# A change to a kernel

A Trainium2 kernel in raw Bass. Each change is traced through the code before it is run; then its result is given, and at the end why.

## The inputs

From the reference program:

~~~python
D_MODEL = 2048
BATCH = 1
SEQ = 256
DEPTH = 1
N_HEADS_MLA = 8
Q_LORA = 512
KV_LORA = 256
MLA_NOPE = 128
MLA_ROPE = 64
MLA_V = 128
MLA_QK = MLA_NOPE + MLA_ROPE
DIL_GROUPS = ((128, 1), (512, 4), (2048, 16))
N_DIL_GROUPS = len(DIL_GROUPS)
N_HEADS_DIL = 8
DIL_HEAD = 128
DIL_ROT = DIL_HEAD // 4
ROPE_THETA = 500000.0
D_FF = 5632
PLE_DIM = 256
EPS = 1e-6
Q_BLOCK = 128
NEG = -1e30
OFF_CQ = 0
OFF_CKV = OFF_CQ + Q_LORA
OFF_KR = OFF_CKV + KV_LORA
OFF_DIL = OFF_KR + MLA_ROPE
DIL_QKV = N_DIL_GROUPS * 3 * N_HEADS_DIL * DIL_HEAD
OFF_GATE = OFF_DIL + DIL_QKV
N_BRANCH = 2
D_IN = OFF_GATE + N_BRANCH * D_MODEL
kernel_name = "hybrid_mla_dilated_gated_macaron"
_drawn_inputs = setup_inputs
def setup_inputs(seed: int = 0) -> dict:
    key = jax.random.key(seed)
    ks = jax.random.split(key, 32)
    f32 = jnp.float32
    def nrm(k, shape, fan):
        return jax.random.normal(k, shape, f32) * fan ** -0.5
    def gain(k, shape):
        return 1.0 + 0.1 * jax.random.normal(k, shape, f32)
    Dp = DEPTH
    return {
        "x": jax.random.normal(ks[0], (BATCH, SEQ, D_MODEL), f32),
        "p": jax.random.normal(ks[1], (DEPTH, BATCH, SEQ, PLE_DIM), f32),
        "positions": jnp.arange(SEQ, dtype=jnp.int32)[None, :]
        + jax.random.randint(ks[2], (BATCH, 1), 0, 4096, dtype=jnp.int32),
        "g_ffn1": gain(ks[3], (Dp, D_MODEL)),
        "w1_gate": nrm(ks[4], (Dp, D_MODEL, D_FF), D_MODEL),
        "w1_up": nrm(ks[5], (Dp, D_MODEL, D_FF), D_MODEL),
        "w1_down": nrm(ks[6], (Dp, D_FF, D_MODEL), D_FF),
        "g_mix": gain(ks[7], (Dp, D_MODEL)),
        "w_in": nrm(ks[8], (Dp, D_MODEL, D_IN), D_MODEL),
        "g_cq": gain(ks[9], (Dp, Q_LORA)),
        "w_uq": nrm(ks[10], (Dp, Q_LORA, N_HEADS_MLA * MLA_QK), Q_LORA),
        "g_ckv": gain(ks[11], (Dp, KV_LORA)),
        "w_ukv": nrm(ks[12], (Dp, KV_LORA, N_HEADS_MLA * (MLA_NOPE + MLA_V)), KV_LORA),
        "g_q_mla": gain(ks[13], (Dp, MLA_QK)),
        "g_k_mla": gain(ks[14], (Dp, MLA_QK)),
        "g_q_dil": gain(ks[15], (Dp, N_DIL_GROUPS, DIL_HEAD)),
        "g_k_dil": gain(ks[16], (Dp, N_DIL_GROUPS, DIL_HEAD)),
        "w_br_mla": nrm(ks[17], (Dp, N_HEADS_MLA * MLA_V, D_MODEL), N_HEADS_MLA * MLA_V),
        "w_br_dil": nrm(ks[18], (Dp, N_HEADS_DIL * DIL_HEAD, D_MODEL), N_HEADS_DIL * DIL_HEAD),
        "w_o": nrm(ks[19], (Dp, D_MODEL, D_MODEL), D_MODEL),
        "g_ffn2": gain(ks[20], (Dp, D_MODEL)),
        "w2_gate": nrm(ks[21], (Dp, D_MODEL, D_FF), D_MODEL),
        "w2_up": nrm(ks[22], (Dp, D_MODEL, D_FF), D_MODEL),
        "w2_down": nrm(ks[23], (Dp, D_FF, D_MODEL), D_FF),
        "g_ple": gain(ks[24], (Dp, D_MODEL)),
        "w_ple_gate": nrm(ks[25], (Dp, D_MODEL, D_MODEL), D_MODEL),
        "w_ple_proj": nrm(ks[26], (Dp, PLE_DIM, D_MODEL), PLE_DIM),
    }
def setup_inputs(seed=0):
    import zlib
    import numpy as np
    out = dict(_drawn_inputs(seed))
    spreads = {}
    factors = {'g_cq': 6.361,
     'g_ckv': 4.235,
     'g_q_mla': 6.081,
     'g_k_mla': 6.695,
     'g_q_dil': 6.84,
     'g_k_dil': 7.211,
     'g_ple': 37.093,
     'g_ffn2': 3.411}
    for name, (base, spread) in spreads.items():
        noise = np.random.default_rng([zlib.crc32(name.encode()), seed]).standard_normal(out[name].shape)
        drawn = base * np.exp(spread * noise) if base else spread * noise
        out[name] = __import__('jax').numpy.asarray(drawn.astype(out[name].dtype))
    for name, factor in factors.items():
        out[name] = (out[name] * factor).astype(out[name].dtype)
    return out
~~~

## The kernel

This version passes the check below. Parts that the changes do not touch are left out, as marked.

~~~python
from contextlib import ExitStack
import concourse.bass as bass
from concourse import mybir
ALU = mybir.AluOpType
ACT = mybir.ActivationFunctionType
AX_X = mybir.AxisListType.X
F32 = mybir.dt.float32
F32R = mybir.dt.float32r
BF16 = mybir.dt.bfloat16
I32 = mybir.dt.int32
U16 = mybir.dt.uint16
ds = bass.ds
P = 128
BANK = 512
SLOTS = 4
UNIT = 1024
EPS = 1e-6
PRIMED = 1
# ... lines 19 to 36 left out
def hybrid_layer(nc, out, x, p, positions, g_ffn1, w1_gate, w1_up, w1_down, g_mix, w_in, g_cq, w_uq,
# ... lines 38 to 40 left out
    _, S, D = x.shape
    FF = w1_gate.shape[2]
    PLE = p.shape[3]
    LQ, LKV = g_cq.shape[1], g_ckv.shape[1]
    QK = g_q_mla.shape[1]
    GROUPS, HD = g_q_dil.shape[1:]
    NOPE = HD
# ... lines 48 to 53 left out
    T, KD, KF = S // P, D // P, FF // P
# ... lines 55 to 57 left out
    NG = LQ // P + LKV // P
    FFN_TURNS, FFN_BODY = FF // BANK, 2 * KD // 2
# ... lines 60 to 72 left out
    with ExitStack() as ctx:
# ... lines 74 to 77 left out
        ps = ctx.enter_context(nc.psum_tensor("ps", [P, 8, BANK], F32))
# ... lines 79 to 81 left out
        ident = sb("ident", [P, P])
        ones, early = sb("ones", [P, P]), sb("early", [P, 1])
        gcol = sb("gcol", [P, 4 * KD + NG + 2])
# ... lines 85 to 90 left out
        KB = 1024
# ... lines 92 to 96 left out
        res = whole("res", 0, [P, T, D])
        hT = whole("hT", 16 * KB, [P, KD, 2, S], F32R)
        hTh, hTl = hT[:, :, 0, :], hT[:, :, 1, :]
        raw = whole("raw", 48 * KB, [P, SLOTS, UNIT])
        wh = whole("wh", 64 * KB, [P, SLOTS, UNIT], F32R)
        wl = whole("wl", 80 * KB, [P, SLOTS, UNIT], F32R)
# ... lines 103 to 112 left out
        sums, ends = at("sums", 12 * KB, [P, 4, BANK]), at("ends", 20 * KB, [P, 4, BANK])
# ... lines 114 to 128 left out
        grow_1, grow_rest = at("grow_1", 16 * KB, [KD, P]), at("grow_rest", 17 * KB, [3 * KD + NG + 2, P])
# ... lines 130 to 169 left out
        raw_in = [sem(f"raw_in{j}") for j in range(SLOTS)]
        hi_ready, lo_ready = sem("hi_ready"), sem("lo_ready")
        unit_done, first_hi = sem("unit_done"), sem("first_hi")
        x_first, x_in = sem("x_first"), [sem(f"x_in{j}") for j in range(4)]
        ident_in, row1_in, rows_in, consts_in, gains_in, p_in = (
            sem(n) for n in ("ident_in", "row1_in", "rows_in", "consts_in", "gains_in", "p_in"))
        ones_ready, gains_turned, gcol_ready, angles_ready, tables_ready = (
            sem(n) for n in ("ones_ready", "gains_turned", "gcol_ready", "angles_ready", "tables_ready"))
        ss_ready, var_ready, dev_ready, inv_ready = (sem(n) for n in ("ss_ready", "var_ready", "dev_ready", "inv_ready"))
        turned, tr_hi, tr_lo = sem("turned"), sem("tr_hi"), sem("tr_lo")
        sig_ready, am_ready, a_raw, ah_ready, a_ready = (
            sem(n) for n in ("sig_ready", "am_ready", "a_raw", "ah_ready", "a_ready"))
        forms_raw, forms_hi, forms_ready, sums_ready, TH_ready, TL_ready, fast_done, p1_out, g1_free, ends_ready, ups_out, a_forms_raw, a_forms_hi, a_forms_ready, g1_out = (
# ... lines 183 to 185 left out
        res_ready = sem("res_ready")
# ... lines 187 to 206 left out
        dve_step = sem("dve_step")
# ... lines 208 to 214 left out
        FAST_TURNS, FAST_PAIRS = range(1, FFN_TURNS - 1), (1, 3, 5)
# ... lines 216 to 222 left out
        def fasts(f, m, index=0):
# ... lines 224 to 227 left out
        def fasts_merge(n):
            i, v = divmod(n - U_MERGE, MERGE_BODY)
            return FFN_FASTS + (i - 1) * len(MERGE_PAIRS) + MERGE_PAIRS.index(v // 2)
# ... lines 231 to 234 left out
        def fasts_down(r, half, i):
            return (r // 2) * FASTS + TURN_FASTS + half * len(DOWN_PAIRS) + DOWN_PAIRS.index(DOWN_ORDER[i // 2])
        def down_forms(r, c):
            return [(r // 2 * len(DOWN_PAIRS) + q, q, p) for q, p in enumerate(DOWN_PAIRS) if p // 2 == c]
        CHUNK_HIGHS = (4, 5, 6, 8, 9, 10, 12, 13)
        LATE_FORMS, LATE_HIGHS, LATE_RESTS = (0, 6, 14), (2, 8, 16), (5, 10, 18)
        def left_blocks(K, k):
# ... lines 242 to 247 stand in the diff
        LAST = [(0, 0, BANK, 4), (0, BANK, UNIT, 5), (1, 0, BANK, 6), (1, BANK, BANK + S, 7), (1, BANK + S, UNIT, 0)]
        PAIRS = [r * KD // 2 + (NG // 2 if r >= 2 else 0) for r in range(4)]
        C_PAIRS = PAIRS[1] + KD // 2
        block = ctx.enter_context(nc.Block())
        @block.sync
        def _(sp):
            def wide(n, j, w, k, c0, width=UNIT, waits=1):
                sp.wait_ge(lo_ready, n + waits - SLOTS)
                sp.dma_start(raw[:, j % SLOTS, 0:width], w[0, k * P:(k + 1) * P, ds(c0, width)])\
                  .then_inc(raw_in[j % SLOTS], 16)
            def square(n, j, w, k, c0, waits=1):
                if waits and not (isinstance(n, int) and n < SLOTS):
                    sp.wait_ge(lo_ready, n + waits - SLOTS)
                sp.dma_start(raw[:, j % SLOTS, :].rearrange("p (k c) -> p k c", k=2),
                             w[0, k * P:(k + 2) * P, ds(c0, BANK)].rearrange("(k p) c -> p k c", p=P))\
                  .then_inc(raw_in[j % SLOTS], 16)
            def load_x(quarter, c0=0, c1=BANK):
                landed = x_first if c1 == S else x_in[quarter]
                c0, c1 = quarter * BANK + c0, quarter * BANK + c1
                sp.dma_start(res[:, :, c0:c1], x[0, :, c0:c1].rearrange("(t p) c -> p t c", p=P))\
                  .then_inc(landed, 16)
            def load_gains():
                r0 = 0
                for g in (g_mix, g_ffn2, g_ple, g_cq, g_ckv, g_q_mla[:, 0:NOPE], g_k_mla[:, 0:NOPE]):
                    n = g.shape[1] // P
                    sp.dma_start(grow_rest[r0:r0 + n, :], g[0].rearrange("(k p) -> k p", p=P)).then_inc(rows_in, 16)
# ... lines 274 to 285 left out
                for t in range(T):
                    sp.dma_start_transpose(planes_T[:, :, :, t * P:(t + 1) * P].rearrange("p b k s -> p (b k) s"),
                                           src[:, t, :, :].rearrange("p b c -> p (b c)")).then_inc(landed, 16)
# ... lines 289 to 299 stand in the diff
                        if m and v == (FFN_BODY - 3 if m in FAST_TURNS else 10):
# ... lines 301 to 307 stand in the diff
                for half in range(2):
                    for i in range(KF):
                        if half == 0 and i == 9:
                            sp.wait_ge(planes_ready, (f + 1) * FFN_TURNS)
                            turn_planes(planes, planes_in)
                        n, k, c0 = u0 + half * KF + i, place_in(KF, i), half * UNIT
# ... lines 314 to 322 left out
            def projection(u0, c0, after=-1):
# ... lines 324 to 382 left out
            for t in range(T):
                sp.wait_ge(res_ready, PRIMED + 12 + t + 1)
                sp.dma_start(out[0, t * P:(t + 1) * P, 0:UNIT], res[:, t, 0:UNIT]).then_inc(out_done, 16)
# ... lines 386 to 391 left out
        def _(pool):
            for s in (a_ready, res_ready, dil_T, dil_ready, m_ready, mprod_ready):
                pool.sem_inc(s, PRIMED)
            pool.memset(ones[:, :], 1.0).then_inc(ones_ready, 1)
        @block.tensor
        def _(pe):
            def wide_tile(j, t, k, hi, lo, b0, width, K):
# ... lines 399 to 401 left out
                for a, w, first, last in ((xh, wh, k == 0, False), (xh, wl, False, False), (xl, wh, False, k == K - 1)):
                    for m, (c, e) in enumerate(cols):
                        mm = pe.matmul(ps[:, b0 + 2 * t + m, 0:e - c], a, w[:, s, c:e], start=first, stop=last)
                return mm
            def wide_unit(n, j, k, hi, lo, b0, width, K, second=None):
                pe.wait_ge(lo_ready, n + 1)
                for t in range(T):
                    if t and second:
                        second()
                    mm = wide_tile(j, t, k, hi, lo, b0, width, K)
                mm.then_inc(unit_done, 1)
            def square_unit(n, j, k, hi, lo, b0, K):
                pe.wait_ge(lo_ready, n + 1)
                s = j % SLOTS
                for t in range(T):
                    for kk in range(2):
                        xh, xl = (a[:, k + kk, t * P:(t + 1) * P] for a in (hi, lo))
                        c = slice(kk * BANK, (kk + 1) * BANK)
                        first, last = k + kk == 0, k + kk == K - 1
                        pe.matmul(ps[:, b0 + t, :], xh, wh[:, s, c], start=first, stop=False)
# ... lines 422 to 448 stand in the diff
                        for t in range(T):
                            mm = pe.transpose(ps[:, b0 + n, s * S + t * P:s * S + (t + 1) * P],
                                              src[:, t, (2 * p + s) * P:(2 * p + s + 1) * P], ident[:, :])
# ... lines 452 to 483 stand in the diff
                last_of_turns(u0, f)
            def last_of_turns(u0, f):
                m = FFN_TURNS - 1
                pe.wait_ge(g1_free, (f + 1) * len(FAST_TURNS))
                for j in range(FFN_BODY):
                    if j == 4:
                        pe.wait_ge(ends_ready, 2 * (f + 1) * len(FAST_TURNS))
# ... lines 491 to 504 stand in the diff
                    if p in FAST_PAIRS:
                        q = FAST_PAIRS.index(p)
                        forms = [(FH[:, a, q, :], FL[:, a, q, :]) for a in range(4)]
                        fast_pair(u + 2 * p, 2 * p, p, hTh, hTl, forms, TH, TL, q == 0, q == len(FAST_PAIRS) - 1,
                                  b0, b0 + 2, b0 + 1, b1, fasts(f, m, q))
                    else:
                        square_unit(u + 2 * p, 2 * p, 2 * p, hTh, hTl, b0, KD)
                        square_unit(u + 2 * p + 1, 2 * p + 1, 2 * p, hTh, hTl, b0 + 2, KD)
            def fast_pair(n, j, p, hi, lo, forms, sum_hi, sum_lo, first, last, b0, c12, c21, b1, count):
# ... lines 514 to 525 left out
                pe.wait_ge(lo_ready, n + 1)
                product(b0, block(kb, 0), weights(s, 1), False, False)
                product(b1, block(ka, 0), weights(s, 0), first, last).then_inc(unit_done, 1)
                pe.wait_ge(lo_ready, n + 2)
# ... lines 530 to 536 left out
            def down(u0, hi, lo, K, r, ready, blocks):
                chunks = 0
                for half in range(2):
                    for i in range(K):
                        k = place_in(K, i)
                        if half == 0 and k // 4 >= chunks:
                            chunks = k // 4 + 1
                            pe.wait_ge(ready, PRIMED + blocks + chunks)
                        if half == 1 and i == 0 and K == KF:
                            pe.wait_ge(g1_out, r - 1 + 1)
                        if half == 1 and i == (39 if K == KF else 6):
                            pe.wait_ge(res_ready, PRIMED + 4 * (r - 1) + 2)
# ... lines 549 to 554 left out
                        elif i % 2 == 0:
                            p, q = k // 2, DOWN_PAIRS.index(k // 2)
                            if q == 0 and half == 0:
                                pe.wait_ge(am_ready, (r // 2 + 1) * T * FFN_TURNS)
                            if q == 0 and half == 1:
                                pe.wait_ge(res_ready, PRIMED + 4 * (r - 1) + 2)
# ... lines 561 to 566 left out
            def score(first, u, scores, bank):
# ... lines 568 to 570 left out
                for c, keys, parts in scores(h, t):
                    for m, (q, k) in enumerate(parts):
                        mm = pe.matmul(flat[:, bank * BANK + c:bank * BANK + c + keys], q, k,
                                       start=(m == 0), stop=(m == len(parts) - 1))
                mm.then_inc(score_done, 1)
            def attention(first, scores, values, n_keys, prob, pT, score_bank, turned_bank, out_bank, between):
                def output(u):
# ... lines 578 to 582 left out
                    for m in range(n):
                        mm = pe.matmul(ps[:, out_bank + u % 2, 0:P], values(h, t, m), pT[:, m * P:(m + 1) * P],
                                       start=(m == 0), stop=(m == n - 1))
                    mm.then_inc(pv_done, 1)
                for u, (h, t) in enumerate(items):
# ... lines 588 to 592 left out
                    for m in range(n_keys * (t + 1)):
                        mm = pe.transpose(flat[:, turned_bank * BANK + m * P:turned_bank * BANK + (m + 1) * P],
                                          prob[:, u % 2, m * P:(m + 1) * P], ident[:, :])
                    mm.then_inc(prob_turned, 1)
                    if u:
                        output(u - 1)
                    between(u)
                output(len(items) - 1)
            pe.wait_ge(ones_ready, 1)
            for _ in range(WARM):
# ... lines 603 to 609 stand in the diff
                pe.matmul(ps[:, 3, 0:P], ones[:, :], ones[:, :], start=True, stop=True)
            gate_up(U_GU1, 0)
            pe.wait_ge(sig_ready, T * FFN_TURNS)
            down(U_DOWN1, aTh, aTl, KF, 1, a_ready, 0)
            for k in range(KD):
                entry(1, k)
                if k % 2 == 0:
                    pe.wait_ge(tr_lo, 2 * PAIRS[1] + k + 2)
                wide_unit(U_LAT + k, k, k, hTh, hTl, 0, LAT, KD)
            for k in range(KD):
                if k == 0:
                    pe.wait_ge(tr_lo, 2 * PAIRS[1] + KD)
                if k == 6:
                    pe.wait_ge(lat_ready, 1)
                    turn(c_tok, range(NG // 2), 0)
                wide_unit(U_V0 + k, k, k, hTh, hTl, 4, UNIT, KD)
            pe.wait_ge(tr_lo, 2 * C_PAIRS + NG)
# ... lines 627 to 638 left out
            def turn_heads(heads):
                for h in heads:
# ... lines 641 to 643 left out
                    for t in range(T):
                        mm = pe.transpose(ps[:, b, S + t * P:S + (t + 1) * P], kv_tok[:, t, c0:c0 + NOPE], ident[:, :])
                    mm.then_inc(mla_turned, 1)
# ... lines 647 to 653 left out
            for k in range(KD):
                if k == 10:
# ... lines 656 to 658 left out
                    for a in range(2):
                        for h2 in range(H // 2):
                            for t in range(T):
                                c0 = (h2 % 2) * S + t * P
                                mm = pe.transpose(ps[:, 4 + 2 * a + h2 // 2, c0:c0 + P],
                                                  rh[:, t, a, 2 * h2:2 * h2 + 2, :].rearrange("p h c -> p (h c)"),
                                                  ident[:, :])
                        mm.then_inc(mla_turned, 1)
# ... lines 667 to 766 left out
            for h in range(2):
                if h:
                    pe.wait_ge(psig_ready, 2)
                for k in range(KD):
                    if h == 0:
# ... lines 772 to 774 left out
                        if k == 10:
                            pe.wait_ge(p_in, 16)
                            pe.wait_ge(tr_lo, 2 * PAIRS[3] + KD)
                            for t in range(T):
                                for c in range(PLE // P):
                                    mm = pe.transpose(ps[:, 5, c * S + t * P:c * S + (t + 1) * P],
                                                      p_tok[:, t, c * P:(c + 1) * P], ident[:, :])
                            mm.then_inc(p_turned, 1)
# ... lines 783 to 792 left out
            pe.wait_ge(lo_ready, UNITS)
            for t, c0, c1, b in LAST:
# ... lines 795 to 797 left out
                for k in range(PLE // P):
                    s, ph, pl = (j + k) % SLOTS, pTh[:, k, t * P:(t + 1) * P], pTl[:, k, t * P:(t + 1) * P]
                    for m, (a, w) in enumerate(((ph, wh), (ph, wl), (pl, wh))):
                        mm = pe.matmul(o, a, w[:, s, c0:c1], start=(k + m == 0),
                                       stop=(k == PLE // P - 1 and m == 2))
                mm.then_inc(last_done, 1)
        @block.scalar
        def _(act):
            act.dma_start(ident[:, :], identity).then_inc(ident_in, 16)
# ... lines 807 to 809 left out
            def split(n, j):
                first = isinstance(n, int) and n < SLOTS
                act.wait_ge(raw_in[j % SLOTS], ((n - j % SLOTS) * (16 // SLOTS) + 16) if not isinstance(n, int)
                            else 16 * (n // SLOTS + 1))
                if not first:
                    act.wait_ge(unit_done, n - (SLOTS - 1))
                act.activation(wh[:, j % SLOTS, :], raw[:, j % SLOTS, :], ACT.Copy).then_inc(hi_ready, 1)
# ... lines 817 to 821 left out
            def high(dst, g0, before, pairs, b0):
                for n, p in enumerate(pairs):
                    act.wait_ge(turned, before + p + 1)
                    for s in range(2):
                        k = 2 * p + s
                        act.activation(dst[:, k, :], ps[:, b0 + n, s * S:(s + 1) * S], ACT.Copy,
                                       scale=gcol[:, g0 + k:g0 + k + 1]).then_inc(tr_hi, 1)
            LEFT, RIGHT = range(KD // 4), range(KD // 4, KD // 2)
            def squares(r, half):
                for t in range(T):
                    if r == 0:
                        act.wait_ge(x_in[2 * half + 1], 16)
                        act.wait_ge(x_in[2 * half], 16)
                        act.wait_ge(x_first, 16)
                    else:
                        act.wait_ge(res_ready, PRIMED + 4 * (r - 1) + 2 * half + t + 1)
                    if 4 * r + 2 * half + t:
                        act.wait_ge(ss_ready, 4 * r + 2 * half + t)
                    c = 2 * half + t
# ... lines 841 to 853 stand in the diff
                    m, v = divmod(n, FFN_BODY)
                    target = n + SLOTS
                    if fast(target) and target % 2:
                        half_split(u0 + target, target)
                        sums_high(fasts(f, target // FFN_BODY, FAST_PAIRS.index(target % FFN_BODY // 2)), sums, TH)
                    else:
# ... lines 860 to 868 stand in the diff
                    if m in FAST_TURNS:
                        if v == 2 * FAST_PAIRS[-1] + 1:
                            act.wait_ge(fast_done, fasts(f, m + 1))
                            act.activation(ends[:, 0, :], ps[:, free_bank(m + 1), :], ACT.Copy).then_inc(p1_out, 1)
                        if v == 4:
                            halves_apart(f, m - 1)
                        if v == FFN_BODY - 3:
                            halves_together(f, m - 1)
                        if v == FFN_BODY - 1:
# ... lines 878 to 890 stand in the diff
                            halves_together(f, m - 1)
                        if m and v in CHUNK_HIGHS:
                            chunk_high(f, CHUNK_HIGHS.index(v))
            def half_split(n, j):
                s = j % SLOTS
                act.wait_ge(raw_in[s], 16 * (n // SLOTS + 1))
                act.wait_ge(unit_done, n - (SLOTS - 1))
                act.activation(wh[:, s, BANK:UNIT], raw[:, s, BANK:UNIT], ACT.Copy).then_inc(hi_ready, 1)
            def sums_high(count, src, dst):
                for a in range(2):
# ... lines 901 to 903 left out
                    act.activation(dst[:, 2 * a:2 * a + 2, :], src[:, 2 * a:2 * a + 2, :], ACT.Copy).then_inc(TH_ready, 1)
            def silu(f, m, gates):
                if f + m:
                    act.wait_ge(am_ready, T * (f * FFN_TURNS + m))
                for t in range(T):
                    act.activation(sg[:, t, :], gates[t], ACT.Silu, scale=inv[:, t:t + 1]).then_inc(sig_ready, 1)
            def halves_apart(f, i):
                act.wait_ge(am_ready, T * (f * FFN_TURNS + i + 1))
                act.activation(planes[:, :, 0, :], gs_16[:, :, :, 0], ACT.Copy)
                act.activation(planes[:, :, 1, :], gs_16[:, :, :, 1], ACT.Copy).then_inc(planes_ready, 1)
            def halves_together(f, i):
                act.wait_ge(planes_in, 16 * T * (f * FFN_TURNS + i + 1))
                act.activation(aR_16[:, 4 * i:4 * i + 4, :, 0], planes_T[:, 0, :, :], ACT.Copy)
                act.activation(aR_16[:, 4 * i:4 * i + 4, :, 1], planes_T[:, 1, :, :], ACT.Copy).then_inc(a_raw, 1)
            def chunk_high(f, i):
                act.wait_ge(a_raw, f * FFN_TURNS + i + 1)
                for count, q, p in down_forms(2 * f + 1, i):
                    act.wait_ge(a_forms_raw, count + 1)
                    act.activation(FH_d[q][:, :, :], forms_d[q][:, :, :], ACT.Copy).then_inc(a_forms_hi, 1)
                act.activation(aTh[:, 4 * i:4 * i + 4, :], aR[:, 4 * i:4 * i + 4, :], ACT.Copy).then_inc(ah_ready, 1)
# ... lines 924 to 930 left out
            def merged_turned(i, step):
                if step == 0:
                    act.wait_ge(m_sum, i + 1)
                    act.activation(planes_m[:, :, 0, :], gs_16[:, :, :, 0], ACT.Copy)
                    act.activation(planes_m[:, :, 1, :], gs_16[:, :, :, 1], ACT.Copy).then_inc(m_planes_ready, 1)
                if step == 1:
                    act.wait_ge(m_planes_in, 16 * T * (i + 1))
                    act.activation(mR_16[:, 4 * i:4 * i + 4, :, 0], planes_T[:, 0, :, :], ACT.Copy)
                    act.activation(mR_16[:, 4 * i:4 * i + 4, :, 1], planes_T[:, 1, :, :], ACT.Copy).then_inc(m_raw, 1)
                if step == 2:
                    act.wait_ge(m_raw, i + 1)
                    act.activation(mTh[:, 4 * i:4 * i + 4, :], mR[:, 4 * i:4 * i + 4, :], ACT.Copy).then_inc(mh_ready, 1)
# ... lines 943 to 988 left out
            def attention(first, prob, pT, oh, n_keys, scale, turned_bank, out_bank, between):
                def out_high(u):
                    h, t = items[u]
                    act.wait_ge(pv_done, first + u + 1)
                    act.activation(oh[:, h, t * P:(t + 1) * P], ps[:, out_bank + u % 2, 0:P], ACT.Copy)\
                       .then_inc(o_hi, 1)
                for u, (h, t) in enumerate(items):
# ... lines 996 to 1000 left out
                    act.activation(pT[:, 0:n], banks(turned_bank, n), ACT.Copy).then_inc(pT_ready, 1)
# ... lines 1002 to 1004 left out
                        out_high(u - 1)
                out_high(len(items) - 1)
                between(len(items) - 1)
# ... lines 1008 to 1021 stand in the diff
                    n = k // 2 - 1
                    act.wait_ge(angles_ready, n + 1)
                    act.activation((sin, cos)[n % 2][:, n // 2, :], turns[:, :], ACT.Sin).then_inc(tables_ready, 1)
            down(U_DOWN1, KF, 1, lambda k: last_a(0, k), tables)
            for k in range(KD):
                ahead(U_LAT + k, k)
                entry(1, k)
            act.wait_ge(inv_ready, 2)
            for t in range(T):
                act.activation(c_tok[:, t, :], banks(2 * t, LAT), ACT.Copy, scale=inv[:, t:t + 1]).then_inc(lat_tok, 1)
# ... lines 1032 to 1045 left out
            for h in range(2):
                for k in range(LQ // P):
                    ahead(U_UQ + h * (LQ // P) + k, k)
                act.activation(q_tok[:, 0, h * HQ:(h + 1) * HQ], banks(4 * h, HQ), ACT.Copy).then_inc(uq_tok, 1)
            for h in range(2):
# ... lines 1051 to 1054 left out
                act.activation(kv_tok[:, 0, h * HK:(h + 1) * HK], banks(4 * h, HK), ACT.Copy).then_inc(ukv_tok, 1)
# ... lines 1056 to 1168 left out
            for i in range(1, MERGE_TURNS):
                for v in range(MERGE_BODY):
# ... lines 1171 to 1179 left out
                    if v == 2 * MERGE_PAIRS[-1] + 1:
                        act.wait_ge(fast_done, fasts_merge(n) + 1)
                        act.wait_ge(mprod_ready, PRIMED + 2 * i)
                        act.activation(ends_m[:, 0, :], ps[:, 4, :], ACT.Copy).then_inc(m_p1_out, 1)
# ... lines 1184 to 1196 left out
            for h in range(2):
                for k in range(KD + PLE // P):
# ... lines 1199 to 1202 left out
                    if h == 0 and k == 10:
                        act.wait_ge(p_turned, 1)
                        act.activation(pTh[:, :, :], ps[:, 5, :].rearrange("p (k s) -> p k s", s=S), ACT.Copy).then_inc(p_hi, 1)
                    if k == KD - 1:
# ... lines 1207 to 1209 left out
                        for t in range(T):
                            if h:
                                act.wait_ge(res_ready, PRIMED + 12 + t + 1)
# ... lines 1213 to 1216 left out
        def _(dve):
            chain = Chain(dve, dve_step)
            def split(n, j):
                dve.wait_ge(hi_ready, n + 1)
                dve.tensor_tensor(wl[:, j % SLOTS, :], raw[:, j % SLOTS, :], wh[:, j % SLOTS, :].bitcast(F32),
                                  ALU.subtract).then_inc(lo_ready, 1)
            def ahead(n, j):
                split(n + SLOTS, j)
# ... lines 1225 to 1230 left out
            def rest(dst, hi, g0, before, pairs, b0):
                for n, p in enumerate(pairs):
                    dve.wait_ge(tr_hi, 2 * (before + p) + 2)
                    for s in range(2):
                        k = 2 * p + s
                        dve.scalar_tensor_tensor(out=dst[:, k, :], in0=ps[:, b0 + n, s * S:(s + 1) * S],
                                                 scalar=gcol[:, g0 + k:g0 + k + 1], in1=hi[:, k, :].bitcast(F32),
# ... lines 1238 to 1246 stand in the diff
                    rsqrt(var, dev, inv, nwt, dev_ready, r + 1).then_inc(inv_ready, 1)
                    dve.wait_ge(inv_ready, r + 1)
            def gate_up(u0, f):
                for n in range(FFN_TURNS * FFN_BODY):
                    m, v = divmod(n, FFN_BODY)
                    target = n + SLOTS
                    if m in FAST_TURNS and v == FFN_BODY - 1:
                        turn_ends(u0 + n + 1, m, f * len(FAST_TURNS))
                    if fast(target) and target % 2:
                        half_split(u0 + target, target)
                        sums_rest(fasts(f, target // FFN_BODY, FAST_PAIRS.index(target % FFN_BODY // 2)), sums, TH, TL)
                    else:
                        ahead(u0 + n, n)
                    if fast(target) and target % 2 == 0:
                        sums_of(u0 + target + 1, target % SLOTS,
                                fasts(f, target // FFN_BODY, FAST_PAIRS.index(target % FFN_BODY // 2)), sums, TL_ready, 2)
# ... lines 1263 to 1268 left out
                    if m in FAST_TURNS and v == 2 * FAST_PAIRS[-1] + 1:
                        first_ends(f, m)
                    if m not in FAST_TURNS:
                        if m and v == FFN_BODY - 1:
                            dve.wait_ge(unit_done, u0 + n + 1)
                            finish_block(f, m, [ps[:, 4 + t, :] for t in range(T)])
                        if m and v - 1 in CHUNK_HIGHS:
                            chunk_rest(f, CHUNK_HIGHS.index(v - 1))
                        if m and v + 1 in CHUNK_HIGHS:
                            chunk_forms(f, CHUNK_HIGHS.index(v + 1))
            def make_forms(f, step):
                hi, lo = (hT[:, 0:3 * KD // 4, a, :].rearrange("p (q k) s -> p q k s", k=4)[:, :, 2:4, :].bitcast(F32)
                          for a in range(2))
                A11, A12 = (whole_x[:, :, k, 0:P] for k in range(2))
# ... lines 1283 to 1288 stand in the diff
                    dve.tensor_tensor(S3, A11, A21, ALU.subtract)
                if step == 2:
                    chain(dve.tensor_tensor(S2, S1, A11, ALU.subtract))
                if step == 3:
# ... lines 1293 to 1297 left out
            def half_split(n, j):
                s = j % SLOTS
                dve.wait_ge(hi_ready, n + 1)
                dve.tensor_tensor(wl[:, s, BANK:UNIT], raw[:, s, BANK:UNIT], wh[:, s, BANK:UNIT].bitcast(F32),
                                  ALU.subtract).then_inc(lo_ready, 1)
            def sums_of(n, s, count, dst, free, halves):
                if count:
                    dve.wait_ge(free, halves * count)
                dve.wait_ge(raw_in[s + 1], 16 * (n // SLOTS + 1))
# ... lines 1307 to 1311 left out
                dve.tensor_tensor(dst[:, 3, :], raw[:, s, BANK:UNIT], dst[:, 2, :], ALU.subtract).then_inc(sums_ready, 1)
# ... lines 1313 to 1317 left out
            def first_ends(f, m):
                b1 = free_bank(m + 1)
                dve.wait_ge(p1_out, f * len(FAST_TURNS) + m)
# ... lines 1321 to 1323 left out
                dve.tensor_tensor(ends[:, 3, :], ps[:, b1 + 3, :], ends[:, 1, :], ALU.add).then_inc(g1_free, 1)
            def turn_ends(units, m, ends_before):
# ... lines 1326 to 1328 left out
                for a in range(2):
                    dve.tensor_tensor(ends[:, 2 * a:2 * a + 2, :], ps[:, b0 + 2 * a:b0 + 2 * a + 2, :],
                                      ends[:, 2 * a:2 * a + 2, :], ALU.add).then_inc(ends_ready, 1)
            def finish_block(f, m, ups):
                if f + m:
                    dve.wait_ge(a_raw, f * FFN_TURNS + m)
                if m in FAST_TURNS:
                    dve.wait_ge(ends_ready, 2 * (f * len(FAST_TURNS) + m))
                if m == 0:
                    dve.wait_ge(ups_out, f + 1)
                for t in range(T):
                    dve.wait_ge(sig_ready, T * (f * FFN_TURNS + m) + t + 1)
                    dve.scalar_tensor_tensor(out=gs[:, t, :], in0=ups[t], scalar=inv[:, t:t + 1], in1=sg[:, t, :],
                                             op0=ALU.mult, op1=ALU.mult).then_inc(am_ready, 1)
            def chunk_forms(f, i):
                for count, q, p in down_forms(2 * f + 1, i):
                    dve.wait_ge(a_raw, f * FFN_TURNS + i + 1)
# ... lines 1346 to 1389 left out
            def down(u0, K, r, factor, last_turn, meanwhile=None):
                for half in range(2):
                    for k in range(K):
                        if k == K - 1:
                            dve.wait_ge(unit_done, u0 + half * K + K)
                            for t in range(T):
                                part = res[:, t, half * UNIT:(half + 1) * UNIT]
                                dve.scalar_tensor_tensor(out=part, in0=banks(4 * half + 2 * t, UNIT), scalar=factor,
                                                         in1=part, op0=ALU.mult, op1=ALU.add).then_inc(res_ready, 1)
# ... lines 1399 to 1444 left out
            def attention(first, prob, masks, ol, oh, n_keys, scale, score_bank, out_bank, between):
# ... lines 1446 to 1454 left out
                    if u + 1 < len(items):
                        norm(first, u + 1, prob, n_keys)
                    if u >= 2:
                        out_rest(u - 2)
# ... lines 1459 to 1467 stand in the diff
                    dve.wait_ge(consts_in, 16 * 2)
                    chain(dve.tensor_copy(pos_f[:, :], pos_i[:, :]))
                if k in (1, 3, 5, 7):
                    n = k // 2
                    t, quarter = n // 2, (n % 2) * 0.25
# ... lines 1473 to 1477 left out
                    chain(dve.tensor_scalar(turns[:, :], angle[:, :], 0.15915494309189535, quarter, ALU.mult, ALU.add))
# ... lines 1479 to 1482 left out
                    chain(dve.tensor_scalar(angle[:, :], angle[:, :], quarter * 6.283185307179586, PI_DOWN,
# ... lines 1484 to 1738 left out
    P, NEG, THETA = 128, -1e30, 500000.0
# ... lines 1740 to 1768 left out
~~~

## The check

Each version is built for the chip and then run in the instruction-level simulator with its race detector on. The run must end, and the outputs must be finite and agree with the reference within bounds. A version can fail by a data race, a semaphore race, a deadlock, NaN or inf, wrong values, a read of memory that it has not written, or a refusal by the build. The simulator fills memory that was never written with NaN and refuses most reads of bytes that still belong to an earlier tile.

## Change 1, to the kernel above

~~~diff
--- before.py
+++ after.py
@@ -242,6 +242,9 @@
             if K == KF:
                 return {39: (0,), 40: (1, 2), 41: (3,)}.get(k, ())
             return {6: (0,), 8: (1,), 10: (2,), 12: (3,)}.get(k, ())
+        X_TURNS = ((1, 0, (1,)), (4, 1, (2, 3)), (7, 2, (4, 5)), (10, 3, (6, 7)))
+        def x_pairs(j):
+            return [p for u, quarter, pairs in X_TURNS if u > 1 and u - 1 == j for p in pairs]
         def free_bank(m):
             return 0 if m % 2 else 4
         items = [(h, t) for h in range(H) for t in range(T)]
@@ -289,11 +292,11 @@
             def gate_up(u0, w_gate, w_up, f):
                 for m in range(FFN_TURNS):
                     for v in range(FFN_BODY):
-                        if f == 0 and m == 0 and v == 1:
+                        if f == 0 and m == 0 and v == 2:
                             load_x(0, S, BANK)
-                        if f == 0 and m == 0 and v in (2, 3, 4):
-                            load_x(v - 1)
-                        if f == 0 and m == 0 and v == 4:
+                        if f == 0 and m == 0 and v in (4, 6, 9):
+                            load_x(1 + (4, 6, 9).index(v))
+                        if f == 0 and m == 0 and v == 10:
                             load_gains()
                         if f == 0 and m == 1 and v == 0:
                             load_tables()
@@ -301,7 +304,7 @@
                             sp.wait_ge(planes_ready, f * FFN_TURNS + m)
                             turn_planes(planes, planes_in)
                         n = m * FFN_BODY + v
-                        p, w = (v // 2, (w_gate, w_up)[v % 2]) if m in FAST_TURNS else (v % 8, (w_gate, w_up)[v // 8])
+                        p, w = (v // 2, (w_gate, w_up)[v % 2]) if m in FAST_TURNS or f + m == 0 else (v % 8, (w_gate, w_up)[v // 8])
                         before = n - SLOTS
                         square(u0 + n, v, w, 2 * p, m * BANK, 2 if before >= 0 and fast(before) and before % 2 == 0 else 1)
             def down(u0, w, f):
@@ -422,27 +425,28 @@
                         pe.matmul(ps[:, b0 + t, :], xh, wl[:, s, c], start=False, stop=False)
                         mm = pe.matmul(ps[:, b0 + t, :], xl, wh[:, s, c], start=False, stop=last)
                 mm.then_inc(unit_done, 1)
-            def first_unit(j):
-                for kk in range(2):
-                    if j == 0 and kk == 0:
+            def first_unit():
+                for k in range(2):
+                    if k == 0:
                         pe.wait_ge(first_hi, 1)
                     else:
-                        pe.wait_ge(hi_ready, j + 1)
-                    k = 2 * j + kk
+                        pe.wait_ge(hi_ready, 1)
                     for t in range(T):
                         for a in (hTh, hTl):
-                            pe.matmul(ps[:, t, :], a[:, k, t * P:(t + 1) * P], wh[:, j, kk * BANK:(kk + 1) * BANK],
+                            pe.matmul(ps[:, 4 + t, :], a[:, k, t * P:(t + 1) * P], wh[:, 0, k * BANK:(k + 1) * BANK],
                                       start=(k == 0 and a is hTh), stop=False)
-                    if j == kk:
-                        pe.wait_ge(x_in[j], 16)
-                        turn(res, (LEFT[1:2], LEFT[2:4])[j], 5 + j)
-                pe.wait_ge(lo_ready, j + 1)
-                for kk in range(2):
-                    k = 2 * j + kk
+                pe.wait_ge(lo_ready, 1)
+                for k in range(2):
                     for t in range(T):
-                        mm = pe.matmul(ps[:, t, :], hTh[:, k, t * P:(t + 1) * P], wl[:, j, kk * BANK:(kk + 1) * BANK],
+                        mm = pe.matmul(ps[:, 4 + t, :], hTh[:, k, t * P:(t + 1) * P], wl[:, 0, k * BANK:(k + 1) * BANK],
                                        start=False, stop=False)
                 mm.then_inc(unit_done, 1)
+            def turn_x(v):
+                for u, quarter, pairs in X_TURNS:
+                    if u == v:
+                        pe.wait_ge(x_in[quarter], 16)
+                        for p in pairs:
+                            turn(res, (p,), p % 4)
             def turn(src, pairs, b0):
                 for n, p in enumerate(pairs):
                     for s in range(2):
@@ -452,32 +456,36 @@
                     mm.then_inc(turned, 1)
             LEFT, RIGHT = range(KD // 4), range(KD // 4, KD // 2)
             def entry(r, j):
-                if j == 0 and r:
+                if j == 0:
                     pe.wait_ge(tr_lo, 2 * PAIRS[r] + KD // 2)
-                if j == (2 if r else 3):
-                    if r == 0:
-                        pe.wait_ge(x_in[2], 16)
-                        pe.wait_ge(x_in[3], 16)
-                        pe.wait_ge(tr_lo, KD // 2)
+                if j == 2:
+                    pe.wait_ge(res_ready, PRIMED + 4 * r)
+                    turn(res, RIGHT, 4)
+            def first_turn(u0):
+                for v in range(FFN_BODY):
+                    p = v // 2
+                    turn_x(v)
+                    if v == 14:
+                        pe.wait_ge(rows_in, 16 * 7)
+                        n = 3 * KD + NG + 2
+                        pe.transpose(ps[:, 0, 0:n], grow_rest[:, :], ident[0:n, 0:n]).then_inc(gains_turned, 1)
+                    pe.wait_ge(tr_lo, 2 * p + 2)
+                    if v == 0:
+                        first_unit()
                     else:
-                        pe.wait_ge(res_ready, PRIMED + 4 * r)
-                    turn(res, RIGHT, 4)
+                        square_unit(u0 + v, v, 2 * p, hTh, hTl, 4 + 2 * (v % 2), KD)
+                pe.wait_ge(gcol_ready, 2)
             def gate_up(u0, f):
                 r = 2 * f
-                for j in range(KD // 2):
-                    entry(r, j)
-                    pe.wait_ge(tr_lo, 2 * PAIRS[r] + 2 * j + 2)
-                    if f == 0 and j == KD // 2 - 1:
-                        pe.wait_ge(rows_in, 16 * 7)
-                        n = 3 * KD + NG + 2
-                        pe.transpose(ps[:, 7, 0:n], grow_rest[:, :], ident[0:n, 0:n]).then_inc(gains_turned, 1)
-                    if f == 0 and j < 2:
-                        first_unit(j)
-                    else:
+                if f == 0:
+                    first_turn(u0)
+                else:
+                    for j in range(KD // 2):
+                        entry(r, j)
+                        pe.wait_ge(tr_lo, 2 * PAIRS[r] + 2 * j + 2)
                         square_unit(u0 + j, j, 2 * j, hTh, hTl, 0, KD)
-                pe.wait_ge(gcol_ready, 2)
-                for j in range(KD // 2):
-                    square_unit(u0 + KD // 2 + j, j, 2 * j, hTh, hTl, 4, KD)
+                    for j in range(KD // 2):
+                        square_unit(u0 + KD // 2 + j, j, 2 * j, hTh, hTl, 4, KD)
                 for m in range(1, FFN_TURNS):
                     if m in FAST_TURNS:
                         fast_turn(u0, f, m)
@@ -491,14 +499,15 @@
                     square_unit(u0 + m * FFN_BODY + j, j, 2 * (j % 8), hTh, hTl, 6 - 2 * (j // 8), KD)
             def fast_turn(u0, f, m):
                 u, b0, b1 = u0 + m * FFN_BODY, free_bank(m), free_bank(m + 1)
-                if m == 1:
+                if m == 1 and f:
                     pe.wait_ge(sig_ready, T * (f * FFN_TURNS + 1))
-                else:
+                elif m > 1:
                     pe.wait_ge(g1_free, f * len(FAST_TURNS) + m - 1)
                 for p in range(KD // 2):
                     if p == FAST_PAIRS[0]:
                         pe.wait_ge(forms_ready, f + 1)
                         if m == 1:
+                            pe.wait_ge(sig_ready, T * (f * FFN_TURNS + 1))
                             pe.wait_ge(ups_out, f + 1)
                         else:
                             pe.wait_ge(ends_ready, 2 * (f * len(FAST_TURNS) + m - 1))
@@ -603,7 +612,7 @@
                 pe.matmul(ps[:, 3, 0:P], ones[:, :], ones[:, :], start=True, stop=True)
             pe.wait_ge(ident_in, 16)
             pe.wait_ge(x_first, 16)
-            turn(res, LEFT[0:1], 4)
+            turn(res, LEFT[0:1], 0)
             pe.wait_ge(row1_in, 16)
             pe.transpose(ps[:, 2, 0:KD], grow_1[:, :], ident[0:KD, 0:KD]).then_inc(gains_turned, 1)
             for _ in range(WARM // 2):
@@ -841,13 +850,16 @@
                     act.activation(junk[:, :], res[:, t, half * UNIT:(half + 1) * UNIT], ACT.Square,
                                    accum_out=ssq[:, c:c + 1]).then_inc(ss_ready, 1)
             def entry(r, j):
-                if r == 0 and j in (3, 4):
-                    squares(r, j - 3)
+                if r == 0 and j in (8, 11):
+                    squares(r, j // 11)
                 if r and j == 0:
                     squares(r, 1)
-                if j == 1:
+                if r and j == 1:
                     high(hTh, r * KD, PAIRS[r], RIGHT, 4)
-                if j == (2 if r else 5):
+                if r == 0:
+                    for p in x_pairs(j):
+                        high(hTh, 0, 0, (p,), p % 4)
+                if j == (2 if r else 12):
                     root(var, dev, var_ready, r + 1, dev_ready)
             def gate_up(u0, f):
                 for n in range(FFN_TURNS * FFN_BODY):
@@ -860,9 +872,9 @@
                         ahead(u0 + n, n)
                     if m == 0:
                         entry(2 * f, v)
-                        if f == 0 and v == KD // 2 - 2:
+                        if f == 0 and v == 13:
                             act.wait_ge(gains_turned, 2)
-                            act.activation(gcol[:, KD:], ps[:, 7, 0:3 * KD + NG + 2], ACT.Copy).then_inc(gcol_ready, 1)
+                            act.activation(gcol[:, KD:], ps[:, 0, 0:3 * KD + NG + 2], ACT.Copy).then_inc(gcol_ready, 1)
                         if v == 12:
                             act.wait_ge(forms_raw, f + 1)
                             act.activation(FH[:, :, :, :], forms[:, :, :, :], ACT.Copy).then_inc(forms_hi, 1)
@@ -878,13 +890,15 @@
                             act.wait_ge(ends_ready, 2 * (f * len(FAST_TURNS) + m) - 1)
                             silu(f, m, [ends[:, t, :] for t in range(T)])
                     else:
-                        if v == KD // 2 - 1:
+                        if v == (KD // 2 - 1 if f + m else FFN_BODY - 1):
                             act.wait_ge(unit_done, u0 + n + 1)
                             act.wait_ge(inv_ready, 2 * f + 1)
-                            silu(f, m, [ps[:, 6 + t if m else t, :] for t in range(T)])
+                            b = 6 if m else 0 if f else 4
+                            silu(f, m, [ps[:, b + t, :] for t in range(T)])
                         if m == 0 and v == FFN_BODY - 1:
                             act.wait_ge(unit_done, u0 + n + 1)
-                            act.activation(ends[:, 2:4, :], ps[:, 4:6, :], ACT.Copy).then_inc(ups_out, 1)
+                            b = 4 if f else 6
+                            act.activation(ends[:, 2:4, :], ps[:, b:b + 2, :], ACT.Copy).then_inc(ups_out, 1)
                         if m and v == 1:
                             halves_apart(f, m - 1)
                         if m and v == 6:
@@ -1008,14 +1022,14 @@
             act.wait_ge(gains_turned, 1)
             act.activation(gcol[:, 0:KD], ps[:, 2, 0:KD], ACT.Copy).then_inc(gcol_ready, 1)
             act.wait_ge(gcol_ready, 1)
-            for n in range(SLOTS):
-                high(hTh, 0, PAIRS[0], LEFT[n:n + 1], 4 + n)
-                if n:
-                    split(n, n)
-                else:
-                    act.wait_ge(raw_in[0], 16)
-                    act.activation(wh[:, 0, 0:BANK], raw[:, 0, 0:BANK], ACT.Copy).then_inc(first_hi, 1)
-                    act.activation(wh[:, 0, BANK:UNIT], raw[:, 0, BANK:UNIT], ACT.Copy).then_inc(hi_ready, 1)
+            high(hTh, 0, 0, (0,), 0)
+            act.wait_ge(raw_in[0], 16)
+            act.activation(wh[:, 0, 0:BANK], raw[:, 0, 0:BANK], ACT.Copy).then_inc(first_hi, 1)
+            act.activation(wh[:, 0, BANK:UNIT], raw[:, 0, BANK:UNIT], ACT.Copy).then_inc(hi_ready, 1)
+            split(1, 1)
+            high(hTh, 0, 0, (1,), 1)
+            split(2, 2)
+            split(3, 3)
             gate_up(U_GU1, 0)
             def tables(k):
                 if k in (2, 4, 6, 8):
@@ -1238,9 +1252,12 @@
                                                  op0=ALU.mult, op1=ALU.subtract).then_inc(tr_lo, 1)
             LEFT, RIGHT = range(KD // 4), range(KD // 4, KD // 2)
             def entry(r, j):
-                if j == 1:
+                if r and j == 1:
                     rest(hTl, hTh, r * KD, PAIRS[r], RIGHT, 4)
-                if j == (2 if r else 5):
+                if r == 0:
+                    for p in x_pairs(j):
+                        rest(hTl, hTh, 0, 0, (p,), p % 4)
+                if j == (2 if r else 12):
                     dve.wait_ge(ss_ready, 4 * r + 4)
                     chain(dve.tensor_tensor(var, ssq[:, 0:2], ssq[:, 2:4], ALU.add))
                     dve.tensor_scalar(var, var, 1.0 / D, EPS, ALU.mult, ALU.add).then_inc(var_ready, 1)
@@ -1283,6 +1300,8 @@
                 A21, A22 = (whole_x[:, :, k, P:S] for k in range(2))
                 S1, S3, S2, S4 = (forms[:, a, :, :] for a in range(4))
                 if step == 0:
+                    if f == 0:
+                        dve.wait_ge(tr_lo, 3 * KD // 4)
                     chain(dve.tensor_tensor(whole_x[:, :, :, :], hi, lo, ALU.add))
                 if step == 1:
                     chain(dve.tensor_tensor(S1, A21, A22, ALU.add))
@@ -1459,9 +1478,12 @@
                 out_rest(len(items) - 2)
                 out_rest(len(items) - 1)
                 between(len(items) - 1)
-            for n in range(SLOTS):
-                rest(hTl, hTh, 0, PAIRS[0], LEFT[n:n + 1], 4 + n)
-                split(n, n)
+            rest(hTl, hTh, 0, 0, (0,), 0)
+            split(0, 0)
+            split(1, 1)
+            rest(hTl, hTh, 0, 0, (1,), 1)
+            split(2, 2)
+            split(3, 3)
             gate_up(U_GU1, 0)
             def angles(k):
                 if k == 0:
~~~

### Trace

1. Hunks in order (KD = 16, T = 2, S = 256, SLOTS = 4, FFN_BODY = 16, eight pairs).
 - Shared helpers: `X_TURNS`, `x_pairs(j)`, giving j=3→(2,3), j=6→(4,5), j=9→(6,7).
 - SP: x loads at v = 2, 4, 6, 9, gains at v = 10; first-turn weights alternate gate/up with p = v//2.
 - PE: `first_unit` writes banks 4, 5; `turn_x` writes bank p%4; `entry` loses its r = 0 arm; new `first_turn`, with gains transposed to bank 0; the `sig_ready` wait of `fast_turn` moves for f = 0; the first turn of x goes to bank 0.
 - ACT: squares at j = 8, 11; highs by `x_pairs`; root at 12; gcol copy from bank 0 at v = 13; silu at v = 15 from banks 4, 5; ups from 6:8; new prologue.
 - DVE: rests by `x_pairs`, var at 12, a `tr_lo` wait in `make_forms`, new prologue.

2. Do weights match units? SP for f+m = 0 gives unit v pair v//2 and matrix v%2. PE takes `2 * p` with p = v//2 and bank `4 + 2 * (v % 2)`: gate in 4, 5, up in 6, 7. Unit 0 starts with `start=(k == 0 and a is hTh)` in both banks; unit 1 starts 6, 7 through `first = k + kk == 0`. Units 14 and 15 stop at k = 15. `first_unit` makes the same three products, hi·hi, lo·hi, hi·lo. Match.

3. Do x quarters match pairs? Pair p is columns 256p to 256p+255. Pair 0 is `x_first`, pair 1 `x_in[0]`, then quarters 1, 2, 3 hold (2,3), (4,5), (6,7), as in `X_TURNS`. SP's index of v in (4,6,9) plus 1 gives quarters 1, 2, 3. `turned` counts pairs in order 0..7, so `before + p + 1` with before = 0 fits.

4. Prologue, can it stall? PE turns pair 0 to bank 0. ACT high(0), then `first_hi`, `hi_ready` 1, split 1, then waits `turned` 2. DVE rest(0) gives `tr_lo` 2, then lo 1, lo 2. PE unit 0 needs `tr_lo` 2 and `lo_ready` 1, both available, then turns pair 1 at v = 1. ACT resumes. `x_in[0]` is issued by SP before unit 2 with no wait for n < 4. No cycle.

5. Middle trips. ACT n = 3: split(7) needs `unit_done` 4, units 0..3; PE then at v = 4 turns pairs 2, 3 before its `tr_lo` 6 wait; ACT high and DVE rest follow. ACT n = 6: split(10) needs `unit_done` 7; PE v = 7 turns 4, 5, and its `tr_lo` 8 is already there. ACT n = 9: `unit_done` 10; PE v = 10 turns 6, 7. SP issues quarter 2 after `lo_ready` 2 and quarter 3 after `lo_ready` 5, long before use. These loops advance.

6. Are turning banks overwritten while read? Banks 2, 3 at v = 4: bank 2 held the first gains, read by ACT before `gcol_ready` 1, which precedes high(0); PE saw `tr_lo` 4 at v = 2. Bank 3 held only PE's own warm matmuls. Banks 0, 1 at v = 7: pairs 0, 1 finished by `tr_lo` 4. Banks 2, 3 at v = 10: `tr_lo` 8 from v = 6. Bank 0 at v = 14: pair 4 finished by `tr_lo` 10 from v = 8. The Trainium skill's PSUM page makes any two engines in one bank and quadrant a collision; within a bank, DVE follows ACT through `tr_hi` 2p+2. Each bank is handed over by a wait.

7. Gains: ACT at n = 13 does split(17) (`unit_done` 14), then waits `gains_turned` 2, which PE gives at v = 14 after `rows_in` 112, all seven DMAs. `sums` spans 12 to 20 KB and covers `grow_rest` at 17 KB. Can `sums_of` overwrite it early? Its first call is DVE n = 14, after split(18), whose `hi_ready` 19 follows ACT's `unit_done` 15. That is unit 14, issued after the transpose, and matmuls complete in order. Ordered. Whether other buffers share 17 KB is in left-out lines.

8. Statistics: squares(0,0) at j = 8, squares(0,1) since 11//11 = 1; they wait for their quarters. DVE at 12 waits `ss_ready` 4; ACT's split(16) precedes root, so DVE reaches `var_ready`. Root precedes ACT's `forms_raw` wait in the same trip. inv is then ready before silu at 15.

9. Forms: DVE's own wait `tr_lo` 12 is met by rest(4), rest(5) at j = 6. A step 0 at v ≤ 5 would hang the queue. The call lines are left out; ACT needs the forms only at v = 12, so a place after 6 is available. Nothing printed contradicts it. Where `junk` lies against `whole_x` and `forms`, now that squares run at 8 and 11, is also left out.

10. Leaving the first turn. PE waits `gcol_ready` 2, so bank 0 has been read; `tr_lo` 16 at v = 14 frees 1, 2, 3. Units 16, 17 write banks 0..3 with no `sig_ready` wait. Does silu still hold anything there? It reads 4, 5 and ups 6:8. At p = 1, b1 = `free_bank(2)` = 4; PE first waits `sig_ready` 2 and `ups_out` 1, so banks 4..7 are free. ACT n = 15: half_split(19) needs `unit_done` 16, sums come from DVE n = 14, raw 19 needs `lo_ready` 16; silu needs `unit_done` 16. None needs unit 18. The chain closes.

11. f = 1: `b` is 0 for silu and 4 for ups, the old banks; v = 7 holds since f+m ≠ 0. The `gcol_ready` 2 wait that was dropped there was met in f = 0. `entry` for r = 1, 2, 3 keeps its `tr_lo` and `res_ready` waits. For m = 10, b = 6 as before.

12. Nothing printed fails. The riskiest new access is PE's product into banks 4..7 at m = 1, closed by the `sig_ready` wait added beside `ups_out`. What remains is unseen aliasing of `junk` and `grow_rest` and the trip of `make_forms` step 0. Forecast: it should pass.

Verdict before the run: it passes the check (chance of passing: 77 in 100).

### Result

The version passed the check.

## Why change 1 passed

A near version failed with a data race:

~~~text
RaceCondition: Single-core race (core 0)
READ(hT_50) without proper synchronization with prior op WRITE(hT_50) which is DVE instruction #22, but this READ is only synchronized with DVE instructions through #21.
[cut]
~~~

From that version to this one:

~~~diff
--- before.py
+++ after.py
@@ -1301,4 +1301,6 @@
                 S1, S3, S2, S4 = (forms[:, a, :, :] for a in range(4))
                 if step == 0:
+                    if f == 0:
+                        dve.wait_ge(tr_lo, 3 * KD // 4)
                     chain(dve.tensor_tensor(whole_x[:, :, :, :], hi, lo, ALU.add))
                 if step == 1:
~~~

The weak place is `make_forms` step 0 on DVE. Its `hi, lo` views take `hT[:, 0:3 * KD // 4, ...]` with k 2:4 of each four, so k = 2, 3, 6, 7, 10, 11: pairs 1, 3, 5. DVE itself writes the low halves in `rest`, and the change moves pairs 4 and 5 to j = 6.

The rule comes from the Trainium skill's VectorE page, and the message agrees: the DRAIN does not make a same-engine read-after-write safe; a semaphore does, and the race detector asks for one (the page also measured that one intervening DVE op removes the stale read on the chip).

Without the new wait, DVE learns of its writes in a circle: PE's `pe.wait_ge(tr_lo, 2 * p + 2)`, `unit_done`, ACT's split, `hi_ready`. With two units per pair, PE waits for `tr_lo` 12 only at v = 10. At DVE trips 8 and 9 the circle proves `tr_lo` 10, that is pair 4.

The near version's message reports hT written by DVE #22 and synchronization only through #21. Likely #22 is the first pair 5 write (k = 10); the call of step 0 is left out. `dve.wait_ge(tr_lo, 3 * KD // 4)` demands 12, all six pairs.

The earlier kernel had the same read without the wait: PE's j = 5 wait for `tr_lo` 12 reached DVE by trip 5. Chip behaviour of either version: not run.

The trace in hindsight. The forecast was right, but the trace passed over the reason that matters. Step 9 met the deciding line and tested it only for a hang ("met by rest(4), rest(5) at j = 6", which is true: 12 increments by then); it never asked why DVE must wait for its own writes. Step 12 then named PE's banks 4..7 as the riskiest access; the near run shows the `hT` read failing instead.

Step 7 on buffers sharing 17 KB, and step 9 on the call place of step 0 and on `junk`, rested on left-out lines. The pass settles these for the simulator: step 0 does not hang, and no aliasing race was reported.

To carry over. When a change slows another engine's waits on a counter, recheck whether an engine that reads back its own writes was ordered only through those waits, and look for its own wait with the count of the last write it reads.
